# A change to a kernel

A Trainium2 kernel in Tile for eight cores. Each change is traced through the code before it is run; then its result is given, and at the end why.

## The inputs

From the reference program:

~~~python
D_MODEL = 1024
BATCH = 1
SEQ = 1024
DEPTH = 1
GRID_W = 64
CTX_LEN = 256
MIX_W = D_MODEL
F_GROUPS = 4
F_DIM = D_MODEL // 8
FOURIER_W = F_GROUPS * F_DIM
GDN_HEADS = 4
GDN_DK = D_MODEL // 8
GDN_DV = D_MODEL // 8
QK_W = GDN_HEADS * GDN_DK
V_W = GDN_HEADS * GDN_DV
IN_W = FOURIER_W + 2 * QK_W + 2 * V_W + 4 * GDN_HEADS
SHORT_CONV = 3
CHUNK = 64
D_FF = ((8 * D_MODEL // 3 + 127) // 128) * 128
EPS = 1e-6
kernel_name = "hybrid_fourier_gdn_convglu_dit"
_drawn_inputs = setup_float32
def setup_float32(seed: int = 0) -> dict:
    key = jax.random.key(0)
    ks = jax.random.split(key, 20)
    f32 = jnp.float32
    def nrm(k, shape, s):
        return jax.random.normal(k, shape, f32) * s
    L = DEPTH
    x = nrm(ks[0], (BATCH, SEQ, D_MODEL), 1.0)
    c = nrm(ks[1], (BATCH, D_MODEL), 1.0)
    ctx = nrm(ks[2], (BATCH, CTX_LEN, D_MODEL), 1.0)
    c_ctx = nrm(ks[3], (D_MODEL,), 1.0)
    w_ada = nrm(ks[4], (L, D_MODEL, 6 * D_MODEL), 0.5 * D_MODEL ** -0.5)
    b_ada = nrm(ks[5], (L, 6 * D_MODEL), 0.02)
    g_pre_mix = 1.0 + nrm(ks[6], (L, D_MODEL), 0.1)
    g_post_mix = 1.0 + nrm(ks[7], (L, D_MODEL), 0.1)
    g_pre_ffn = 1.0 + nrm(ks[8], (L, D_MODEL), 0.1)
    g_post_ffn = 1.0 + nrm(ks[9], (L, D_MODEL), 0.1)
    w_in = nrm(ks[10], (L, D_MODEL, IN_W), D_MODEL ** -0.5)
    w_qkv_conv = nrm(ks[11], (L, SHORT_CONV, 2 * QK_W + V_W), SHORT_CONV ** -0.5)
    a_log = jnp.log(jax.random.uniform(ks[12], (L, 2, GDN_HEADS), f32, minval=1.0, maxval=16.0))
    dt = jnp.exp(jax.random.uniform(ks[13], (L, 2, GDN_HEADS), f32,
                                    minval=math.log(1e-3), maxval=math.log(1e-1)))
    dt_bias = dt + jnp.log(-jnp.expm1(-dt))
    g_gdn = 1.0 + nrm(ks[14], (L, GDN_DV), 0.1)
    w_fourier = nrm(ks[15], (L, F_GROUPS, F_DIM, F_DIM), F_DIM ** -0.5)
    w_out = nrm(ks[16], (L, MIX_W, D_MODEL), MIX_W ** -0.5)
    w_up = nrm(ks[17], (L, D_MODEL, 2 * D_FF), D_MODEL ** -0.5)
    w_dwc = nrm(ks[18], (L, 3, 3, D_FF), 1.0 / 3.0)
    w_down = nrm(ks[19], (L, D_FF, D_MODEL), D_FF ** -0.5)
    return {"x": x, "c": c, "ctx": ctx, "c_ctx": c_ctx, "w_ada": w_ada, "b_ada": b_ada,
            "g_pre_mix": g_pre_mix, "g_post_mix": g_post_mix, "g_pre_ffn": g_pre_ffn,
            "g_post_ffn": g_post_ffn, "w_in": w_in, "w_qkv_conv": w_qkv_conv, "a_log": a_log,
            "dt_bias": dt_bias, "g_gdn": g_gdn, "w_fourier": w_fourier, "w_out": w_out,
            "w_up": w_up, "w_dwc": w_dwc, "w_down": w_down}
def setup_float32(seed=0):
    import zlib
    import numpy as np
    out = dict(_drawn_inputs(seed))
    spreads = {}
    factors = {'ctx': 19.384, 'c_ctx': 21.404, 'g_gdn': 2.798}
    for name, (base, spread) in spreads.items():
        noise = np.random.default_rng([zlib.crc32(name.encode()), seed]).standard_normal(out[name].shape)
        drawn = base * np.exp(spread * noise) if base else spread * noise
        out[name] = __import__('jax').numpy.asarray(drawn.astype(out[name].dtype))
    for name, factor in factors.items():
        out[name] = (out[name] * factor).astype(out[name].dtype)
    return out
def setup_inputs():
    return {k: jnp.asarray(v).astype(jnp.bfloat16) for k, v in setup_float32(0).items()}
~~~

## The kernel

This version passes the check below. Parts that the changes do not touch are left out, as marked.

~~~python
import numpy as np
import ml_dtypes
from concourse import mybir
import concourse.bass as bass
BF = mybir.dt.bfloat16
F32 = mybir.dt.float32
ACT = mybir.ActivationFunctionType
ALU = mybir.AluOpType
G = [list(range(8))]
NC = 10
CT = (128, 128, 96)
LEVELS = (2, 4, 8, 16, 32, 64)
def input_shard_spec():
    return {
        "a_log": (None, "hbm", ("core_a", "core_b")),
        "dt_bias": (None, "hbm", ("core_a", "core_b")),
        "w_dwc": (None, None, None, ("core_a", "core_b", "hbm")),
    }
def _bf(a):
    return np.ascontiguousarray(a.astype(np.float32).astype(ml_dtypes.bfloat16))
def _constants():
    i = np.arange(128)
    ident = np.eye(128)
# ... lines 24 to 46 left out
    sel = np.zeros((32, 10, 128), np.float32)
# ... lines 48 to 52 left out
def kernel(tc, ins, outs):
    nc = tc.nc
    pid = nc.partition_id()
    hh = pid // 2
# ... lines 57 to 64 left out
    sel_d = nc.inline_tensor(sel_np, name="sel_c")
    mm = nc.tensor.matmul
    V, S, P = nc.vector, nc.scalar, nc.gpsimd
    ld = nc.sync.dma_start
    def T(pool, shape, dt=BF, name=None, tag="", bufs=None, offset=None):
        kw = {} if offset is None else {"offset": offset}
        return pool.tile(shape, dt, name=name, tag=tag or name, bufs=bufs, **kw)
    with tc.sbuf_pool(name="cp", bufs=1) as cp, tc.sbuf_pool(name="xp", bufs=1) as xp, \
            tc.sbuf_pool(name="hp", bufs=1) as hp, tc.sbuf_pool(name="wp", bufs=1) as wp, \
            tc.psum_pool(name="pp", bufs=8) as pp:
        def ps(name="ps"):
            return pp.tile([128, 512], F32, name=name, tag="ps")
# ... lines 77 to 81 left out
        mod2_all = T(cp, [2, 8, 256], BF, "mod2_all")
        u_my = T(cp, [128, 512], BF, "u_my")
        u_all = T(cp, [128, 8, 512], BF, "u_all")
        osend = T(cp, [128, 8, 128], BF, "osend")
        orecv = T(cp, [128, 8, 128], BF, "orecv")
        h2 = [T(cp, [128, 4, 128], BF, f"h2_{c}") for c in range(2)]
        h2_all = [T(cp, [128, 2, 8, 256], BF, f"h2_all{c}") for c in range(2)]
        uf = u_all[:].rearrange("p r f -> p (r f)")
        arecv = [uf[:, 1024 * c:1024 * c + 1024].rearrange("p (r t) -> p r t", r=8) for c in range(3)]
        absend = T(cp, [128, 8, 2], F32, "absend")
        abr = T(cp, [128, 8, 2], F32, "abr")
        rawr = [T(wp, [128, 8, 130], BF, f"rawr{t}", offset=30720 + 2080 * t) for t in range(3)]
        permt = T(cp, [128, 259], BF, "permt")
        perm, ident = permt[:, 0:128], permt[:, 128:256]
        cbf = T(cp, [128, cbf_np.shape[1]], BF, "cbf")
        cf = T(cp, [128, 256], F32, "cf")
        sel = T(cp, [32, 10, 128], BF, "sel")
        anti = cbf[:, 0:128]
        ccos, csin = cbf[:, 128:256], cbf[:, 256:384]
        maskadd = cbf[:, 384:640]
        m1 = cbf[:, 640:768]
        lvm = [cbf[:, 768 + 64 * k:832 + 64 * k] for k in range(6)]
        triu, onesf = cf[:, 0:128], cf[:, 128:256]
        onesb = T(cp, [128, 128], BF, "onesb")
        sm = T(cp, [128, 16], F32, "sm")
        V.memset(onesb[:], 1.0)
        V.memset(sm[:, 1:2], 1e-6)
        V.memset(sm[:, 0:1], -0.5)
        mhalf, eps = sm[:, 0:1], sm[:, 1:2]
        with tc.collective(replica_groups=G, shared_outs=[t[:] for t in [mod1_all, modc_all, mod2_all, u_all, orecv, abr] + rawr + h2_all], sems=20) as cc:
            sems = list(cc.sems)
            def allgather(dst, src):
                sem = sems.pop()
                n = cc.remote_dma_broadcast_einops(dst, src, remote_sem=sem, repeat="R p f -> S p R f")
                cc.wait_inc(sem, n, acquire=[dst])
            def alltoall(dst, src):
                sem = sems.pop()
                n = cc.remote_dma_broadcast_einops(dst, src, remote_sem=sem, rearrange="R p S f -> S p R f")
                cc.wait_inc(sem, n, acquire=[dst])
            c2r = T(cp, [128, 2, 8], BF, "c2r")
            ld(out=c2r[:, 0, :], in_=ins["c"][0].rearrange("(p k) -> p k", p=128))
            S.dma_start(out=c2r[:, 1, :], in_=ins["c_ctx"].rearrange("(p k) -> p k", p=128))
            S.activation(sm[:, 3:4], eps, ACT.Exp)
            wada1 = T(cp, [128, 8, 256], BF, "wada1")
            ld(out=wada1[:], in_=ins["w_ada"][0][:, bass.ds(pid * 256, 256)].rearrange("(p k) n -> p k n", p=128))
            ld(out=permt[:], in_=perm_d[bass.ds(pid, 1)].rearrange("o p f -> (o p) f"))
            brow = T(cp, [24, 2, 128], BF, "brow")
            ld(out=brow[0:16, 0, :], in_=ins["b_ada"][0][0:2048].rearrange("(t p) -> t p", p=128))
            ld(out=brow[16:24, 0, :], in_=ins["g_pre_mix"][0].rearrange("(t p) -> t p", p=128))
            xt = [T(xp, [128, 1024], BF, f"xt{c}", offset=2048 * c) for c in range(2)]
            xo = T(cp, [128, 1024], BF, "xo")
            xh = T(xp, [2, 1024], BF, "xh", offset=10336)
            ld(out=xo[:], in_=x[0][bass.ds(pid * 128, 128), :])
            for i, off in enumerate((1023, 128)):
                ld(out=xh[i:i + 1, :], in_=x[0][bass.ds((pid * 128 + off) % 1024, 1), :])
            for c in range(2):
                ld(out=xt[c][:], in_=ctx[0][bass.ds((dd * (1 - 2 * c) + c) * 128, 128), :])
            wab16 = T(cp, [128, 8, 16], BF, "wab16")
            P.dma_start(out=wab16[:], in_=w_in[0][:, 2560:2576].rearrange("(k p) n -> p k n", p=128))
            cw = T(cp, [128, 3, 3], BF, "cw")
            for j in range(3):
                P.dma_start(out=cw[:, :, j:j + 1], in_=ins["w_qkv_conv"][0][bass.ds(dd * (2 - 2 * j) + j, 1)].rearrange("o (t g p) -> p t (o g)", p=128, g=4)[:, :, bass.ds(hh, 1)])
            al = T(cp, [1, 2], BF, "al")
            P.dma_start(out=al[:, 0:1], in_=ins["a_log"][0])
            P.dma_start(out=al[:, 1:2], in_=ins["dt_bias"][0])
            ce = T(cp, [128, 2, 8], F32, "ce")
            c2 = T(cp, [128, 8, 2], BF, "c2")
            wq = T(wp, [128, 8, 3, 512], BF, "wq", offset=0)
            cst = T(cp, [128, 8, 256], BF, "cst")
            wf = T(cp, [128, 4, 128], BF, "wf")
            g8 = T(cp, [8, 256], BF, "g8")
            b2 = T(cp, [2, 256], BF, "b2")
            gg = T(cp, [128, 128], BF, "gg")
            dwr = T(cp, [9, 352], BF, "dwr")
            def more_loads(ts):
                for t in ts:
                    ld(out=wq[:, :, t, :], in_=w_in[0][:, 512 * (t + 1):512 * (t + 2)].rearrange("(k p) n -> p k n", p=128))
                if 0 in ts:
                    return
                ld(out=cf[:], in_=cf_d[:])
                ld(out=cbf[:], in_=cbf_d[:])
                ld(out=sel[:], in_=sel_d[:].rearrange("p (c t) -> p c t", c=10))
            def later_loads():
                ld(out=cst[:], in_=cs_d[bass.ds(pid, 1)].rearrange("o p (r n) -> (o p) r n", r=8))
                ld(out=wf[:], in_=ins["w_fourier"][0].rearrange("g m d -> m g d"))
                ld(out=brow[0:16, 1, :], in_=ins["b_ada"][0][3072:5120].rearrange("(t p) -> t p", p=128))
                ld(out=brow[16:24, 1, :], in_=ins["g_pre_ffn"][0].rearrange("(t p) -> t p", p=128))
                ld(out=g8[0:4, :], in_=ins["g_post_mix"][0].rearrange("(t n) -> t n", t=4))
                ld(out=g8[4:8, :], in_=ins["g_post_ffn"][0].rearrange("(t n) -> t n", t=4))
                ld(out=b2[:], in_=ins["b_ada"][0:1, bass.ds((pid // 4) * 2048 + pid * 256 + 2048, 256)].broadcast_to([2, 256]))
                ld(out=gg[:], in_=ins["g_gdn"][0:1, :].broadcast_to([128, 128]))
                ld(out=dwr[:], in_=ins["w_dwc"][0].rearrange("a b n -> (a b) n"))
                ld(out=wu[:], in_=w_in[0][:, 0:512].rearrange("(k p) n -> p k n", p=128))
                ld(out=wz[:], in_=w_in[0][:, 2048:2560].rearrange("(k p) n -> p k n", p=128))
                ld(out=wadac[:], in_=ins["w_ada"][0][:, bass.ds(pid * 256 + 3072, 256)].rearrange("(p k) n -> p k n", p=128))
                for k in range(8):
                    ld(out=wout[k][:], in_=ins["w_out"][0][k * 128:(k + 1) * 128, :])
                for t in (1, 0):
                    ld(out=wup[:, t], in_=ins["w_up"][0][:, bass.ds(pid * 352 + 2816 * t, 352)].rearrange("(k p) n -> p k n", p=128))
            bcol = T(cp, [128, 2, 24], F32, "bcol")
            A1 = T(cp, [128, 8, 2], F32, "A1")
            B1 = T(cp, [128, 8, 2], F32, "B1")
            ss = T(cp, [128, 16], F32, "ss")
            rs = T(cp, [128, 16], F32, "rs")
            junk = T(cp, [128, 1024], BF, "junk")
            junk2 = T(cp, [128, 1024], BF, "junk2")
            hT = T(hp, [128, 40, 256], BF, "hT", offset=0)[:, 0:8, :]
            hTo = T(cp, [128, 8, 130], BF, "hTo")
            hb = T(cp, [128, 8, 2], F32, "hb")
            wab = T(cp, [128, 8, 2], BF, "wab")
            permf = T(wp, [128, 128], F32, "permf", offset=28672)
            bias = T(cp, [128, 2], F32, "bias")
            nega = T(cp, [128, 1], F32, "nega")
            rawp = T(wp, [128, 3, 258], BF, "rawp", offset=24576)
            send = [T(xp, [128, 8, 130], BF, f"send{t}", offset=4096 + 2080 * t) for t in range(3)]
            cdg = T(cp, [128, 9, 128], BF, "cdg", tag="QD")
            cwf = T(cp, [128, 3, 3], F32, "cwf")
            kq = T(cp, [128, NC, 2, 128], BF, "kq")
            vT = T(cp, [128, NC, 128], BF, "vT")
            ET = T(wp, [128, NC, 256], BF, "ET", offset=43008)
            chunks = ((0, 256, 1), (256, 512, 259), (768, 512, 771))
            slot = [dd * (7 - 2 * i) + i for i in range(8)]
            def rstd(dst, src, n, w):
                p = dst.shape[0]
                V.tensor_scalar(dst, src, 1.0 / n, 1e-6, op0=ALU.mult, op1=ALU.add)
                P.tensor_tensor(dst, dst, mhalf[0:p].broadcast_to([p, w]), op=ALU.pow)
            def sumsq(src, col, act):
                p = src.shape[0]
                if act:
                    S.activation(junk[0:p], src, ACT.Square, accum_out=ss[0:p, col:col + 1])
                else:
                    V.scalar_tensor_tensor(junk2[0:p], src, 1.0, src, op0=ALU.mult, op1=ALU.mult, accum_out=ss[0:p, col:col + 1])
            def modulated(act, dst, src, kk, s):
                if act:
                    S.activation(dst, src, ACT.Identity, scale=A1[:, kk, s:s + 1], bias=B1[:, kk, s:s + 1])
                else:
                    V.tensor_scalar(dst, src, A1[:, kk, s:s + 1], B1[:, kk, s:s + 1], op0=ALU.mult, op1=ALU.add)
            ET_ = mybir.EngineType
            with tc.manual_schedule(engines={ET_.PE, ET_.Activation, ET_.DVE, ET_.SP}):
                for col in (0, 257):
                    V.memset(rawp[:, :, col:col + 1], 0.0)
                S.activation(ce[:], c2r[:], ACT.Exp, scale=-1.0)
                V.tensor_scalar(ce[:], ce[:], 1.0, None, op0=ALU.add)
                V.reciprocal(ce[:], ce[:])
                V.tensor_tensor(c2[:].rearrange("p k s -> p s k"), c2r[:], ce[:], op=ALU.mult)
                pm = ps("pm")
                for j in range(2):
                    for k in range(8):
                        mm(pm[:, 2 * j:2 * j + 2], wada1[:, k, j * 128:(j + 1) * 128], c2[:, k, :], start=k == 0, stop=k == 7)
                V.tensor_copy(mod1[:], pm[:, 0:4])
                allgather(mod1_all[:], mod1[:])
                sumsq(xo[:], 10, True)
                S.copy(wq[0:1, 0, 1, 0:1], junk[0:1, 0:1])
                more_loads((1, 0))
                pb = ps("pb")
                mm(pb[:, 0:24], brow[:, 0, :], ident[0:24, 0:24], start=True, stop=True)
                V.tensor_copy(bcol[:, 0, :], pb[:, 0:24])
                def warm1(n):
                    pwm = ps("pwm")
                    for i in range(n):
                        mm(pwm[:, 0:128], onesb[:], onesb[:], start=True, stop=True)
                warm1(30)
                sumsq(xh[:], 11, False)
                sumsq(xt[0][:], 0, True)
                sumsq(xt[1][:], 1, True)
                rstd(rs[:, 10:11], ss[:, 10:11], 1024, 1)
                rstd(rs[0:2, 11:12], ss[0:2, 11:12], 1024, 1)
                Pdo = T(cp, [128, 128], BF, "Pd", bufs=3)
                V.tensor_scalar(Pdo[:], ident, rs[:, 10:11], None, op0=ALU.mult)
                dh = T(cp, [2, 2], BF, "dh")
                V.tensor_scalar(dh[:], ident[0:2, 0:2], rs[0:2, 11:12], None, op0=ALU.mult)
                pto = [ps(f"pto{q}") for q in range(4)]
                for kk in range(8):
# ... lines 255 to 288 left out
                for t in range(2):
                    V.tensor_copy(wab[:, :, t:t + 1], wab16[:, :, bass.ds(dd * 4 + hh + 8 * t, 1)])
                V.tensor_copy(permf[:], perm)
                pal = pto[3][:, 256:258]
                mm(pal, onesb[0:1, :], al[:], start=True, stop=True)
                V.tensor_copy(bias[:], pal)
                S.activation(nega[:], bias[:, 0:1], ACT.Exp)
                def own(t):
                    for b in range(2):
                        pk = ps("pk")
                        for h in range(2):
                            for k in range(8):
                                mm(pk[:, 130 * h:130 * h + 130], wq[:, k, t, (2 * b + h) * 128:(2 * b + h + 1) * 128], hTo[:, k, :], start=k == 0, stop=k == 7)
                        dst = send[t][:, 4 * b:4 * b + 4, :].rearrange("p (h d) n -> p h d n", d=2)
                        srcv = pk[:, 0:260].rearrange("p (h n) -> p h n", h=2)
                        for d in range(2):
                            (S.copy if b else V.tensor_copy)(dst[:, :, d, :], srcv[:, :, ::-1] if d else srcv)
                    alltoall(rawr[t][:], send[t][:])
                own(1)
                pyr = ps("pyr")
                for c in range(2):
                    for k in range(8):
                        mm(pyr[:, 2 * c:2 * c + 2], hT[:, k, c * 128:(c + 1) * 128], wab[:, k, :], start=k == 0, stop=k == 7)
                for i in range(8):
                    mm(pyr[:, 4 + 2 * i:6 + 2 * i], permf[:], abr[:, bass.ds(slot[i], 1), :].rearrange("p o w -> p (o w)"), start=True, stop=True)
                y = T(cp, [128, 2, NC], F32, "y")
                abv = pyr[:, 0:20].rearrange("p (c w) -> p w c", w=2)
                V.tensor_copy(y[:, 0, :], abv[:, 0, :])
                V.tensor_scalar(y[:, 1, :], abv[:, 1, :], bias[:, 1:2], None, op0=ALU.add)
                ya = T(cp, [128, 2, NC], F32, "ya")
                S.activation(ya[:, 1, :], y[:, 1, :], ACT.Abs)
                S.activation(ya[:, 0, :], y[:, 0, :], ACT.Exp, scale=-1.0)
                S.activation(ya[:, 1, :], ya[:, 1, :], ACT.Exp, scale=-1.0)
                S.activation(ya[:, 1, :], ya[:, 1, :], ACT.Ln, bias=1.0)
                own(0)
                V.tensor_copy(cwf[:], cw[:])
                for t in (1, 0, 2):
                    for j in range(3):
                        V.tensor_scalar(cdg[:, 3 * t + j, :], ident, cwf[:, t, j:j + 1], None, op0=ALU.mult)
                own(2)
                def context(t):
                    pr = ps("pr")
                    for k in range(8):
                        mm(pr[:, 0:256], wq[:, k, t, bass.ds(hh * 128, 128)], hT[:, k, :], start=k == 0, stop=k == 7)
                    S.copy(rawp[:, t, 1:257], pr[:, 0:256])
                context(1)
                S.activation(sm[:, 4:5], ya[:, 1, 0:1], ACT.Exp)
                beta = T(cp, [128, NC], F32, "beta")
                V.tensor_scalar(beta[:], ya[:, 0, :], 1.0, None, op0=ALU.add)
                V.reciprocal(beta[:], beta[:])
                V.scalar_tensor_tensor(ya[:, 1, :], y[:, 1, :], 0.0, ya[:, 1, :], op0=ALU.max, op1=ALU.add)
                gv = T(cp, [128, NC], F32, "gv")
                V.tensor_scalar(gv[:], ya[:, 1, :], nega[:], -1.0, op0=ALU.mult, op1=ALU.mult)
                context(0)
                pgc = ps("pgc")
                mm(pgc[:, 0:NC], triu, gv[:], start=True, stop=True)
                mm(pgc[:, 16:16 + NC], onesf, gv[:], start=True, stop=True)
                context(2)
                wu = T(wp, [128, 8, 512], BF, "wu", offset=0)
                wz = T(wp, [128, 8, 512], BF, "wz", offset=8192)
                wadac = T(cp, [128, 8, 256], BF, "wadac", tag="wada1")
                wout = [T(xp, [128, 1024], BF, f"wout{k}", offset=2048 * k) for k in range(8)]
                wup = T(cp, [128, 2, 8, 352], BF, "wup")
                V.tensor_copy(cst[0:1, 0, 0:1], gv[0:1, 0:1])
                later_loads()
                gc = T(cp, [128, 2, 16], F32, "gc")
                V.tensor_copy(gc[:, :, 0:NC], pgc[:, 0:32].rearrange("p (a b) -> p a b", a=2)[:, :, 0:NC])
                gcc, gl = gc[:, 0, 0:NC], gc[:, 1, 0:NC]
                Rs = T(cp, [128, 3, NC], BF, "Rs")
                R1 = T(cp, [128, NC], F32, "R1")
                V.tensor_copy(Rs[:, 0, :], gcc)
                V.tensor_tensor(R1[:], gcc, Rs[:, 0, :], op=ALU.subtract)
                V.tensor_copy(Rs[:, 1, :], R1[:])
                V.tensor_tensor(R1[:], R1[:], Rs[:, 1, :], op=ALU.subtract)
                V.tensor_copy(Rs[:, 2, :], R1[:])
                prw = ps("prw")
                prb = prw[:].bitcast(BF)
                nc.tensor.transpose(prb[0:30, 0:128], Rs[:].rearrange("p s c -> p (s c)"), ident)
                Rr = T(cp, [30, 128], BF, "Rr")
                V.tensor_copy(Rr[:], prb[0:30, 0:128])
                cj = T(cp, [128, NC], F32, "cj")
                V.tensor_scalar(cj[:], gcc, -1.0, None, op0=ALU.mult)
                ex = T(cp, [128, 3, NC], F32, "ex")
                V.tensor_copy(ex[:, 0, :], gcc)
                V.tensor_tensor(ex[:, 1, :], gl, gcc, op=ALU.subtract)
                V.tensor_copy(ex[:, 2, :], gl)
                S.activation(ex[:], ex[:], ACT.Exp)
                V.tensor_scalar(ex[:, 0, :], ex[:, 0, :], -1.0, None, op0=ALU.mult)
                V.tensor_copy(sm[0:1, 5:6], hT[0:1, 0, 0:1])
            eqT = T(xp, [128, NC, 128], BF, "eqT", offset=16384)
            def decays(c):
                pe = ps("pe")
                mm(pe[:, 0:384], sel[0:30, c, :], Rr[:].unsqueeze(1).broadcast_to([30, 3, 128]), start=True, stop=False)
                mm(pe[:, 0:256], ident, maskadd, start=False, stop=True)
                S.activation(ET[:, c, :], pe[:, 0:256], ACT.Exp, bias=cj[:, c:c + 1])
                S.activation(eqT[:, c, :], pe[:, 256:384], ACT.Exp)
            sse = T(cp, [128, NC, 2], F32, "sse")
            prt = T(cp, [128, NC, 2], F32, "prt")
            cb = T(cp, [128, NC], F32, "cb")
            kd = T(cp, [128, NC], F32, "kd")
            V.memset(sm[:, 6:7], -0.5)
            V.memset(sm[:, 7:8], 0.5)
            expo = sm[:, 6:8]
            sq = T(cp, [128, NC, 2, 128], BF, "sq")
            def silu2(dst, src, tag, view=lambda a: a):
                th = T(cp, [128, 512], F32, "th", tag=tag)
                n = src.shape[-1]
                S.activation(th[:, 0:n], src, ACT.Tanh, scale=0.5)
                V.scalar_tensor_tensor(dst, view(th[:, 0:n]), 1.0, view(src), op0=ALU.add, op1=ALU.mult)
            def conv(ci):
                t0, n, r0 = chunks[ci]
                c0, c1 = t0 // 128, (t0 + n) // 128
                for t in (1, 0, 2):
                    if t != 1:
                        yield
                    pc = ps("pc")
                    if ci == 0:
                        for j in range(3):
                            mm(pc[:, 0:n], cdg[:, 3 * t + j, :], rawp[:, t, j:j + n], start=j == 0, stop=j == 2)
                    else:
                        for c in range(c0, c1):
                            for j in range(3):
                                mm(pc[:, (c - c0) * 128:(c - c0 + 1) * 128], cdg[:, 3 * t + j, :], rawr[t][:, bass.ds(slot[c - 2], 1), j:j + 128].rearrange("p o n -> p (o n)"), start=j == 0, stop=j == 2)
                    dst = vT[:, c0:c1, :] if t == 2 else kq[:, c0:c1, t, :]
                    silu2(dst, pc[:, 0:n], ("junk", "junk2")[(t + ci) % 2], lambda a: a.rearrange("p (c t) -> p c t", t=128))
                V.tensor_tensor(sq[:, c0:c1], kq[:, c0:c1], kq[:, c0:c1], op=ALU.mult)
            def norms(ci):
                t0, n, r0 = chunks[ci]
                c0, c1 = t0 // 128, (t0 + n) // 128
                pg = ps("pg")
                for c in range(c0, c1):
                    for w in range(2):
                        mm(pg[:, 2 * (c - c0) + w:2 * (c - c0) + w + 1], sq[:, c, w, :], onesb[:, 0:1], start=True, stop=True)
                pgv = pg[:, 0:2 * (c1 - c0)].rearrange("p (c w) -> p c w", w=2)
                V.tensor_scalar(sse[:, c0:c1, 1], pgv[:, :, 1], 0.25, 1e-6, op0=ALU.mult, op1=ALU.add)
                V.tensor_scalar(sse[:, c0:c1, 0], pgv[:, :, 0], 128.0, 512e-6, op0=ALU.mult, op1=ALU.add)
                V.reciprocal(cb[:, c0:c1], sse[:, c0:c1, 1])
                V.scalar_tensor_tensor(cb[:, c0:c1], cb[:, c0:c1], 0.25, beta[:, c0:c1], op0=ALU.mult, op1=ALU.mult)
                V.tensor_tensor(kd[:, c0:c1], ex[:, 1, c0:c1], cb[:, c0:c1], op=ALU.mult)
                P.tensor_tensor(prt[:, c0:c1, :], sse[:, c0:c1, :], expo.unsqueeze(1).broadcast_to([128, c1 - c0, 2]), op=ALU.pow)
            for _ in conv(0):
                pass
# ... lines 431 to 434 left out
            for c in range(2, 4):
                decays(c)
            norms(0)
            for i, _ in enumerate(conv(2)):
                if i == 0:
                    decays(4)
                    norms(1)
                else:
                    decays(5)
            pu = ps("pu")
            for k in range(8):
                mm(pu[:], hTo[:, k, 1:129], wu[:, k, :], start=k == 0, stop=k == 7)
            S.copy(u_my[:], pu[:])
            allgather(u_all[:], u_my[:])
            def front():
                norms(2)
                yield
                for c in range(6, NC):
                    decays(c)
                    yield
            GA = T(cp, [128, NC, 3, 128], BF, "GA")
            F = T(cp, [128, NC, 2, 128], BF, "F")
            QD = T(cp, [128, NC, 128], BF, "QD")
            UW = T(cp, [128, NC, 2, 128], BF, "UW", tag="sq")
            Xl = [T(hp, [128, NC, 128], BF, f"X{i}", offset=2560 * i) for i in range(6)]
            MT = T(hp, [128, NC, 128], BF, "MT", offset=15360)
            RT = T(hp, [128, NC, 128], BF, "RT", offset=17920)
            TT = T(cp, [128, NC, 128], BF, "TT")
            Tm = T(cp, [128, NC, 128], BF, "Tm")
            for i in range(6):
                P.memset(Xl[i][:], 0.0)
            def prep(c):
                pk = ps("pk")
                mm(pk[:, 0:256], kq[:, c, 1, :], kq[:, c, :, :], start=True, stop=True)
                V.scalar_tensor_tensor(GA[:, c, 1:3, :], pk[:, 0:256].rearrange("p (a b) -> p a b", a=2), cb[:, c:c + 1], ET[:, c, :].rearrange("p (a b) -> p a b", a=2), op0=ALU.mult, op1=ALU.mult)
                P.tensor_tensor(QD[:, c, :], kq[:, c, 0, :], eqT[:, c, :], op=ALU.mult)
                pkt = ps("pkt")
                pkb = pkt[:].bitcast(BF)
                nc.tensor.transpose(pkb[:, 0:128], kq[:, c, 1, :], ident)
                nc.tensor.transpose(pkb[:, 128:256], vT[:, c, :], ident)
                S.activation(F[:, c, 0, :], pkb[:, 128:256], ACT.Copy, scale=prt[:, c, 1:2])
                V.tensor_scalar(F[:, c, 1, :], pkb[:, 0:128], ex[:, 0, c:c + 1], None, op0=ALU.mult)
                S.activation(GA[:, c, 0, :], pkb[:, 0:128], ACT.Copy, scale=kd[:, c:c + 1])
            state, ready, done = [None], set(), [0]
            def scan(c):
                Sp = state[0]
                if c < NC - 1:
                    pst = ps("pst")
                    mm(pst[:, 0:128], GA[:, c, 0, :], UW[:, c, 0, :], start=True, stop=c == 0)
                    if c:
                        mm(pst[:, 0:128], MT[:, c, :], Sp[:], start=False, stop=True)
                    Sn = T(cp, [128, 128], BF, "Sn", bufs=3)
                    V.tensor_copy(Sn[:], pst[:, 0:128])
                    state[0] = Sn
                if c >= 2:
                    po = ps("po")
                    mm(po[:, 0:128], GA[:, c, 1, :], UW[:, c, 0, :], start=True, stop=False)
                    mm(po[:, 0:128], RT[:, c, :], Sp[:], start=False, stop=True)
                    i = c - 2
                    S.activation(osend[:, bass.ds(dd * (7 - 2 * i) + i, 1), :], po[:, 0:128].unsqueeze(1), ACT.Copy, scale=prt[:, c, 0:1])
            def batch(b0, nb, add):
                v3 = lambda t: t[:, b0:b0 + nb, :]
# ... lines 497 to 510 left out
                for lv, s in enumerate(LEVELS):
                    X = Xl[lv]
# ... lines 513 to 534 left out
                def uw(c):
                    puw = ps("puw")
                    for e in range(2):
                        mm(puw[:, 256 * e:256 * e + 256], TT[:, c + e, :], F[:, c + e, :, :], start=True, stop=True)
                    dst, srcv = UW[:, c:c + 2, :, :], puw[:].rearrange("p (c a b) -> p c a b", c=2, a=2)
                    (S.copy if c % 4 else V.tensor_copy)(dst, srcv)
                def mr(c):
                    pw = ps("pw")
                    for e in range(2):
                        mm(pw[:, 256 * e:256 * e + 256], UW[:, c + e, 1, :], GA[:, c + e, 0:2, :], start=True, stop=False)
                        mm(pw[:, 256 * e + 128:256 * e + 256], ident, QD[:, c + e, :], start=False, stop=True)
                    for e in range(2):
                        V.scalar_tensor_tensor(MT[:, c + e, :], ident, ex[:, 2, c + e:c + e + 1], pw[:, 256 * e:256 * e + 128], op0=ALU.mult, op1=ALU.add)
                    S.copy(RT[:, c:c + 2, :], pw[:].rearrange("p (c a b) -> p c a b", c=2, a=2)[:, :, 1, :])
                def go(c):
                    ready.update((c, c + 1))
                    while done[0] in ready:
                        scan(done[0])
                        done[0] += 1
                pairs = list(range(b0, b0 + nb, 2))
                uw(pairs[0])
                yield
                for i, c in enumerate(pairs):
                    if i + 1 < len(pairs):
                        uw(pairs[i + 1])
                    mr(c)
                    yield
                    if i:
                        go(pairs[i - 1])
                        yield
                go(pairs[-1])
            yTf = T(cp, [128, 4, 128], BF, "yTf")
            yTd = T(cp, [128, 4, 128], BF, "yTd")
            bc = T(cp, [128, 2, 1024], BF, "bc")
            A2 = T(cp, [128, 8], F32, "A2")
            B2 = T(cp, [128, 8], F32, "B2")
            zs = T(cp, [128, 512], BF, "zs")
            def filler():
                AB = T(cp, [128, 2, 512], BF, "AB", tag="junk2")
                for t, tab in ((0, ccos), (1, csin)):
                    pf = ps("pf")
                    mm(pf[:], tab, wf[:].rearrange("m g d -> m (g d)"), start=True, stop=True)
                    S.copy(AB[:, t, :], pf[:])
                    yield
                pmc = ps("pmc")
                for j in range(2):
                    for k in range(8):
                        mm(pmc[:, j:j + 1], wadac[:, k, j * 128:(j + 1) * 128], c2[:, k, 0:1], start=k == 0, stop=k == 7)
                V.tensor_copy(modc[:], pmc[:, 0:2])
                allgather(modc_all[:], modc[:])
                wadar = T(cp, [128, 8, 256], BF, "wadar", tag="wada1")
                ld(out=wadar[:], in_=ins["w_ada"][0][:, bass.ds((pid // 4) * 2048 + pid * 256 + 2048, 256)].rearrange("(p k) n -> p k n", p=128))
                yield
                pb2 = ps("pb2")
                mm(pb2[:, 0:24], brow[:, 1, :], ident[0:24, 0:24], start=True, stop=True)
                V.tensor_copy(bcol[:, 1, :], pb2[:, 0:24])
                yield
                for gi in range(4):
                    pl = ps("pl")
                    for r in range(8):
                        mm(pl[:, 0:256], u_all[:, r, gi * 128:(gi + 1) * 128], cst[:, r, :], start=r == 0, stop=r == 7)
                    cl = T(cp, [128, 256], BF, "cl", bufs=2)
                    V.tensor_copy(cl[:], pl[:, 0:256])
                    yield
                    py = ps("py")
                    mm(py[:, 0:128], AB[:, 0, gi * 128:(gi + 1) * 128], cl[:, 0:128], start=True, stop=False)
                    mm(py[:, 0:128], AB[:, 1, gi * 128:(gi + 1) * 128], cl[:, 128:256], start=False, stop=True)
                    V.tensor_copy(yTf[:, gi, :], py[:, 0:128])
                    yield
                pz = ps("pz")
                for k in range(8):
                    mm(pz[:], hTo[:, k, 1:129], wz[:, k, :], start=k == 0, stop=k == 7)
                    if k == 3:
                        yield
                silu2(zs[:], pz[:], "junk")
                zv = zs[:].rearrange("p (h e) -> p h e", h=4)
                V.scalar_tensor_tensor(zv, zv, 0.5, gg[:].unsqueeze(1).broadcast_to([128, 4, 128]), op0=ALU.mult, op1=ALU.mult)
                yield
                pm2 = ps("pm2")
                for k in range(8):
                    mm(pm2[0:2, 0:256], c2[:, k, 0:1].broadcast_to([128, 2]), wadar[:, k, :], start=k == 0, stop=k == 7)
                m2 = T(cp, [2, 256], F32, "m2")
                V.tensor_tensor(m2[:], pm2[0:2, 0:256], b2[:], op=ALU.add)
                pgt = ps("pgt")
                mm(pgt[0:2, 0:256], permt[0:8, 256:257].broadcast_to([8, 2]), g8[:], start=True, stop=True)
                V.tensor_tensor(mod2[:], m2[:], pgt[0:2, 0:256], op=ALU.mult)
                allgather(mod2_all[:], mod2[:])
                yield
                mcv = modc_all[:].rearrange("p r j -> p (r j)")
                V.tensor_tensor(B2[:], mcv[:, 0:8], bcol[:, 1, 0:8], op=ALU.add)
                V.tensor_tensor(A2[:], mcv[:, 8:16], bcol[:, 1, 8:16], op=ALU.add)
                V.scalar_tensor_tensor(A2[:], A2[:], 1.0, bcol[:, 1, 16:24], op0=ALU.add, op1=ALU.mult)
                yield
            gens = {"a": batch(0, 6, True), "front": front(), "b": batch(6, 4, False), "f": filler()}
            start = {"a": 0, "front": 0, "b": 7, "f": 8}
            rnd = 0
            while gens:
                for key in list(gens):
                    if rnd >= start[key]:
                        try:
                            next(gens[key])
                        except StopIteration:
                            del gens[key]
                rnd += 1
            alltoall(orecv[:], osend[:])
            wdn = [T(wp, [128, 3, 1024], BF, f"wdn{r}", offset=6144 * r) for r in range(8)]
            wd = ins["w_down"][0].rearrange("(r n) m -> n r m", r=8)
            late = (0, 1, 2)
            def load_down(r):
                ld(out=wdn[r][:, 0:2, :], in_=wd[0:256, r].rearrange("(c p) m -> p c m", p=128))
                ld(out=wdn[r][0:96, 2, :], in_=wd[256:352, r])
# ... lines 646 to 652 left out
            junk2 = T(cp, [128, 1024], BF, "junk2b", tag="Tm")
            osb = T(cp, [128, 512], BF, "osb", tag="u_my")
            x2 = T(cp, [128, 1024], F32, "x2", tag="kq")
            x2b = T(cp, [128, 1024], BF, "x2b", tag="junk2")
# ... lines 657 to 663 left out
            PT = 6
# ... lines 665 to 669 left out
            with tc.manual_schedule(engines={ET_.PE, ET_.Activation, ET_.DVE}):
                def gains(r):
                    pbc = ps("pbc")
                    mm(pbc[:], onesb[0:1, :], mod2_all[0:1, 2 * r:2 * r + 2, :], start=True, stop=True)
                    return pbc
                def keep_gain(r, pbc):
                    S.copy(bc[:, r // 2, (r % 2) * 512:(r % 2 + 1) * 512], pbc[:])
                def warm(n):
                    pwm = ps("pwm")
                    for i in range(n):
                        mm(pwm[:], ident, cst[:, 0:2, :], start=True, stop=True)
# ... lines 681 to 714 left out
                def scaled(parts, gain, col):
                    for i, (src, sl) in enumerate(parts):
                        sc = st[:, col + 1 + i % 2:col + 2 + i % 2]
                        S.activation(junk[:, sl], src, ACT.Square, accum_out=sc)
                        V.tensor_tensor(yg[:, sl], src, gain[:, sl], op=ALU.mult)
                        if i:
                            V.scalar_tensor_tensor(st[:, col:col + 1], sc, 1.0 / 1024, st[:, col:col + 1], op0=ALU.mult, op1=ALU.add)
                        else:
                            V.tensor_scalar(st[:, col:col + 1], sc, 1.0 / 1024, 1e-6, op0=ALU.mult, op1=ALU.add)
                        if i == len(parts) - 1:
                            P.tensor_tensor(st[:, col:col + 1], st[:, col:col + 1], mhalf, op=ALU.pow)
                        yield
# ... lines 727 to 731 left out
                def square(q):
                    S.activation(junk[:, quarter[q]], pys[q][:, 0:256], ACT.Square, accum_out=sp[:, 8 + q:9 + q])
                def square_yg(q):
                    S.activation(junk[:, quarter[q]], yg[:, quarter[q]], ACT.Square, accum_out=sp[:, q:q + 1])
                def gain_yg(q):
                    V.tensor_tensor(yg[:, quarter[q]], pys[q][:, 0:256], G1[:, quarter[q]], op=ALU.mult)
                def cross(q):
                    V.scalar_tensor_tensor(junk2[:, quarter[q]], yg[:, quarter[q]], 2.0 / 1024, xo[:, quarter[q]], op0=ALU.mult, op1=ALU.mult, accum_out=sp[:, 4 + q:5 + q])
# ... lines 740 to 802 left out
                    def part(t, qs):
                        for q in qs:
                            for hf in range(2):
                                for k in range(2):
                                    kk = 2 * q + k
                                    mm(banks[1 - t][hf][0:n, :], wup[:, t, kk, ct * 128:ct * 128 + n], h2_all[q // 2][:, q % 2, 4 * hf:4 * hf + 4, k * 128:(k + 1) * 128], start=kk == 0, stop=kk == 7)
# ... lines 809 to 818 left out
                def keep_val(ct, banks):
                    for hf in range(2):
                        S.copy(val[ct][0:CT[ct], hf, :], banks[hf][0:CT[ct], :])
                def view(t):
                    return t.rearrange("p (r w) -> p r w", w=64)
                def win(ct, hf, k):
                    return gp[ct][0:CT[ct], 8 * hf + k // 3:8 * hf + k // 3 + 8, k % 3:k % 3 + 64]
                def scale_tap(dst, ct, hf, k):
                    S.activation(view(dst), win(ct, hf, k), ACT.Copy, scale=dwc[0:CT[ct], ct, k:k + 1])
                def taps(ct, ks, first=None):
                    n = CT[ct]
                    for k in ks:
                        for hf in range(2):
                            acc = cacc[ct][0:n, hf, :]
                            V.scalar_tensor_tensor(view(acc), win(ct, hf, k), dwc[0:n, ct, k:k + 1], view(first[hf][0:n, :] if first else acc), op0=ALU.mult, op1=ALU.add)
                        first = None
                def pool_tap(ct, hf, k, old, slot):
                    n = CT[ct]
                    tmp = T(xp, [128, 512], F32, f"tmp{ct}{k}{hf}", offset=2048 * slot)
                    scale_tap(tmp[0:n, :], ct, hf, k)
                    P.tensor_tensor(cacc[ct][0:n, hf, :], old, tmp[0:n, :], op=ALU.add)
                def gate(ct, between=None):
                    n = CT[ct]
                    sgs = []
                    for hf in range(2):
                        sg = T(cp, [128, 512], BF, "sg", tag=("QD", "Tm")[hf])
                        S.activation(sg[0:n, :], cacc[ct][0:n, hf, :], ACT.Silu)
                        sgs.append(sg)
                    if between:
                        between()
                    for hf in range(2):
                        V.tensor_tensor(asend[ct][0:n, 4 * hf:4 * hf + 4, :], sgs[hf][0:n, :].rearrange("p (s t) -> p s t", s=4), val[ct][0:n, hf, :].rearrange("p (s t) -> p s t", s=4), op=ALU.mult)
                    alltoall(arecv[ct], asend[ct][:])
                accs = [ps(f"acc{i}") for i in range(3)]
                cols = [half[0], quarter[2], quarter[3]]
                def down(ct):
                    n = CT[ct]
                    for m in range(3):
                        w = cols[m].stop - cols[m].start
                        for r in range(8):
                            mm(accs[m][:, 0:w], arecv[ct][0:n, r, :], wdn[r][0:n, ct, cols[m]], start=ct == 0 and r == 0, stop=ct == 2 and r == 7)
# ... lines 860 to 897 left out
~~~

## The check

Each version is built for the chip and then run in the instruction-level simulator with its race detector on. The run must end, and the outputs must be finite and agree with the reference within bounds. A version can fail by a data race, a semaphore race, a deadlock, NaN or inf, wrong values, a read of memory that it has not written, or a refusal by the build. The simulator fills memory that was never written with NaN and refuses most reads of bytes that still belong to an earlier tile. Tile gives a tile its slot at its first write; tiles of one tag take their slots in the order in which the code first writes them, while other ready work may be reordered; a deadlock over slots is found when the kernel is built.

## Change 1, to the kernel above

~~~diff
--- before.py
+++ after.py
@@ -95,7 +95,7 @@
         perm, ident = permt[:, 0:128], permt[:, 128:256]
         cbf = T(cp, [128, cbf_np.shape[1]], BF, "cbf")
         cf = T(cp, [128, 256], F32, "cf")
-        sel = T(cp, [32, 10, 128], BF, "sel")
+        sel = T(cp, [128, 10, 128], BF, "sel")
         anti = cbf[:, 0:128]
         ccos, csin = cbf[:, 128:256], cbf[:, 256:384]
         maskadd = cbf[:, 384:640]
@@ -160,7 +160,7 @@
                     return
                 ld(out=cf[:], in_=cf_d[:])
                 ld(out=cbf[:], in_=cbf_d[:])
-                ld(out=sel[:], in_=sel_d[:].rearrange("p (c t) -> p c t", c=10))
+                ld(out=sel[0:32], in_=sel_d[:].rearrange("p (c t) -> p c t", c=10))
             def later_loads():
                 ld(out=cst[:], in_=cs_d[bass.ds(pid, 1)].rearrange("o p (r n) -> (o p) r n", r=8))
                 ld(out=wf[:], in_=ins["w_fourier"][0].rearrange("g m d -> m g d"))
@@ -185,11 +185,12 @@
             rs = T(cp, [128, 16], F32, "rs")
             junk = T(cp, [128, 1024], BF, "junk")
             junk2 = T(cp, [128, 1024], BF, "junk2")
-            hT = T(hp, [128, 40, 256], BF, "hT", offset=0)[:, 0:8, :]
+            hT = T(hp, [128, 8, 256], BF, "hT", offset=15360)
             hTo = T(cp, [128, 8, 130], BF, "hTo")
             hb = T(cp, [128, 8, 2], F32, "hb")
             wab = T(cp, [128, 8, 2], BF, "wab")
             permf = T(wp, [128, 128], F32, "permf", offset=28672)
+            Rr = T(cp, [128, 128], BF, "Rr")
             bias = T(cp, [128, 2], F32, "bias")
             nega = T(cp, [128, 1], F32, "nega")
             rawp = T(wp, [128, 3, 258], BF, "rawp", offset=24576)
@@ -218,12 +219,17 @@
                     V.tensor_scalar(dst, src, A1[:, kk, s:s + 1], B1[:, kk, s:s + 1], op0=ALU.mult, op1=ALU.add)
             ET_ = mybir.EngineType
             with tc.manual_schedule(engines={ET_.PE, ET_.Activation, ET_.DVE, ET_.SP}):
+                Xl = [T(hp, [128, NC, 128], BF, f"X{i}", offset=2560 * i) for i in range(6)]
+                V.memset(sel[:], 0.0)
+                V.memset(Rr[:], 0.0)
                 for col in (0, 257):
                     V.memset(rawp[:, :, col:col + 1], 0.0)
                 S.activation(ce[:], c2r[:], ACT.Exp, scale=-1.0)
                 V.tensor_scalar(ce[:], ce[:], 1.0, None, op0=ALU.add)
                 V.reciprocal(ce[:], ce[:])
                 V.tensor_tensor(c2[:].rearrange("p k s -> p s k"), c2r[:], ce[:], op=ALU.mult)
+                for i in range(6):
+                    V.memset(Xl[i][:], 0.0)
                 pm = ps("pm")
                 for j in range(2):
                     for k in range(8):
@@ -320,37 +326,17 @@
                 S.activation(ya[:, 0, :], y[:, 0, :], ACT.Exp, scale=-1.0)
                 S.activation(ya[:, 1, :], ya[:, 1, :], ACT.Exp, scale=-1.0)
                 S.activation(ya[:, 1, :], ya[:, 1, :], ACT.Ln, bias=1.0)
+                S.activation(sm[:, 4:5], ya[:, 0, 0:1], ACT.Exp)
                 own(0)
-                V.tensor_copy(cwf[:], cw[:])
-                for t in (1, 0, 2):
-                    for j in range(3):
-                        V.tensor_scalar(cdg[:, 3 * t + j, :], ident, cwf[:, t, j:j + 1], None, op0=ALU.mult)
-                own(2)
-                def context(t):
-                    pr = ps("pr")
-                    for k in range(8):
-                        mm(pr[:, 0:256], wq[:, k, t, bass.ds(hh * 128, 128)], hT[:, k, :], start=k == 0, stop=k == 7)
-                    S.copy(rawp[:, t, 1:257], pr[:, 0:256])
-                context(1)
-                S.activation(sm[:, 4:5], ya[:, 1, 0:1], ACT.Exp)
                 beta = T(cp, [128, NC], F32, "beta")
                 V.tensor_scalar(beta[:], ya[:, 0, :], 1.0, None, op0=ALU.add)
                 V.reciprocal(beta[:], beta[:])
                 V.scalar_tensor_tensor(ya[:, 1, :], y[:, 1, :], 0.0, ya[:, 1, :], op0=ALU.max, op1=ALU.add)
                 gv = T(cp, [128, NC], F32, "gv")
                 V.tensor_scalar(gv[:], ya[:, 1, :], nega[:], -1.0, op0=ALU.mult, op1=ALU.mult)
-                context(0)
                 pgc = ps("pgc")
                 mm(pgc[:, 0:NC], triu, gv[:], start=True, stop=True)
                 mm(pgc[:, 16:16 + NC], onesf, gv[:], start=True, stop=True)
-                context(2)
-                wu = T(wp, [128, 8, 512], BF, "wu", offset=0)
-                wz = T(wp, [128, 8, 512], BF, "wz", offset=8192)
-                wadac = T(cp, [128, 8, 256], BF, "wadac", tag="wada1")
-                wout = [T(xp, [128, 1024], BF, f"wout{k}", offset=2048 * k) for k in range(8)]
-                wup = T(cp, [128, 2, 8, 352], BF, "wup")
-                V.tensor_copy(cst[0:1, 0, 0:1], gv[0:1, 0:1])
-                later_loads()
                 gc = T(cp, [128, 2, 16], F32, "gc")
                 V.tensor_copy(gc[:, :, 0:NC], pgc[:, 0:32].rearrange("p (a b) -> p a b", a=2)[:, :, 0:NC])
                 gcc, gl = gc[:, 0, 0:NC], gc[:, 1, 0:NC]
@@ -361,11 +347,15 @@
                 V.tensor_copy(Rs[:, 1, :], R1[:])
                 V.tensor_tensor(R1[:], R1[:], Rs[:, 1, :], op=ALU.subtract)
                 V.tensor_copy(Rs[:, 2, :], R1[:])
+                V.tensor_copy(cwf[:], cw[:])
+                for t in (1, 0, 2):
+                    for j in range(3):
+                        V.tensor_scalar(cdg[:, 3 * t + j, :], ident, cwf[:, t, j:j + 1], None, op0=ALU.mult)
+                own(2)
                 prw = ps("prw")
                 prb = prw[:].bitcast(BF)
                 nc.tensor.transpose(prb[0:30, 0:128], Rs[:].rearrange("p s c -> p (s c)"), ident)
-                Rr = T(cp, [30, 128], BF, "Rr")
-                V.tensor_copy(Rr[:], prb[0:30, 0:128])
+                V.tensor_copy(Rr[0:30, :], prb[0:30, 0:128])
                 cj = T(cp, [128, NC], F32, "cj")
                 V.tensor_scalar(cj[:], gcc, -1.0, None, op0=ALU.mult)
                 ex = T(cp, [128, 3, NC], F32, "ex")
@@ -374,11 +364,25 @@
                 V.tensor_copy(ex[:, 2, :], gl)
                 S.activation(ex[:], ex[:], ACT.Exp)
                 V.tensor_scalar(ex[:, 0, :], ex[:, 0, :], -1.0, None, op0=ALU.mult)
-                V.tensor_copy(sm[0:1, 5:6], hT[0:1, 0, 0:1])
+                def context(t):
+                    pr = ps("pr")
+                    for k in range(8):
+                        mm(pr[:, 0:256], wq[:, k, t, bass.ds(hh * 128, 128)], hT[:, k, :], start=k == 0, stop=k == 7)
+                    S.copy(rawp[:, t, 1:257], pr[:, 0:256])
+                context(1)
+                context(0)
+                context(2)
+                wu = T(wp, [128, 8, 512], BF, "wu", offset=0)
+                wz = T(wp, [128, 8, 512], BF, "wz", offset=8192)
+                wadac = T(cp, [128, 8, 256], BF, "wadac", tag="wada1")
+                wout = [T(xp, [128, 1024], BF, f"wout{k}", offset=2048 * k) for k in range(8)]
+                wup = T(cp, [128, 2, 8, 352], BF, "wup")
+                V.tensor_copy(cst[0:1, 0, 0:1], gv[0:1, 0:1])
+                later_loads()
             eqT = T(xp, [128, NC, 128], BF, "eqT", offset=16384)
             def decays(c):
                 pe = ps("pe")
-                mm(pe[:, 0:384], sel[0:30, c, :], Rr[:].unsqueeze(1).broadcast_to([30, 3, 128]), start=True, stop=False)
+                mm(pe[:, 0:384], sel[:, c, :], Rr[:].unsqueeze(1).broadcast_to([128, 3, 128]), start=True, stop=False)
                 mm(pe[:, 0:256], ident, maskadd, start=False, stop=True)
                 S.activation(ET[:, c, :], pe[:, 0:256], ACT.Exp, bias=cj[:, c:c + 1])
                 S.activation(eqT[:, c, :], pe[:, 256:384], ACT.Exp)
@@ -441,11 +445,6 @@
                     norms(1)
                 else:
                     decays(5)
-            pu = ps("pu")
-            for k in range(8):
-                mm(pu[:], hTo[:, k, 1:129], wu[:, k, :], start=k == 0, stop=k == 7)
-            S.copy(u_my[:], pu[:])
-            allgather(u_all[:], u_my[:])
             def front():
                 norms(2)
                 yield
@@ -456,13 +455,10 @@
             F = T(cp, [128, NC, 2, 128], BF, "F")
             QD = T(cp, [128, NC, 128], BF, "QD")
             UW = T(cp, [128, NC, 2, 128], BF, "UW", tag="sq")
-            Xl = [T(hp, [128, NC, 128], BF, f"X{i}", offset=2560 * i) for i in range(6)]
             MT = T(hp, [128, NC, 128], BF, "MT", offset=15360)
             RT = T(hp, [128, NC, 128], BF, "RT", offset=17920)
             TT = T(cp, [128, NC, 128], BF, "TT")
             Tm = T(cp, [128, NC, 128], BF, "Tm")
-            for i in range(6):
-                P.memset(Xl[i][:], 0.0)
             def prep(c):
                 pk = ps("pk")
                 mm(pk[:, 0:256], kq[:, c, 1, :], kq[:, c, :, :], start=True, stop=True)
@@ -570,6 +566,12 @@
             B2 = T(cp, [128, 8], F32, "B2")
             zs = T(cp, [128, 512], BF, "zs")
             def filler():
+                pu = ps("pu")
+                for k in range(8):
+                    mm(pu[:], hTo[:, k, 1:129], wu[:, k, :], start=k == 0, stop=k == 7)
+                S.copy(u_my[:], pu[:])
+                allgather(u_all[:], u_my[:])
+                yield
                 AB = T(cp, [128, 2, 512], BF, "AB", tag="junk2")
                 for t, tab in ((0, ccos), (1, csin)):
                     pf = ps("pf")
@@ -626,7 +628,7 @@
                 V.scalar_tensor_tensor(A2[:], A2[:], 1.0, bcol[:, 1, 16:24], op0=ALU.add, op1=ALU.mult)
                 yield
             gens = {"a": batch(0, 6, True), "front": front(), "b": batch(6, 4, False), "f": filler()}
-            start = {"a": 0, "front": 0, "b": 7, "f": 8}
+            start = {"a": 0, "front": 0, "b": 7, "f": 3}
             rnd = 0
             while gens:
                 for key in list(gens):
~~~

### Trace

1. The diff in order.
   - `sel` grows from 32 to 128 partitions, and its load writes `sel[0:32]`.
   - `hT` becomes [128, 8, 256] at hp offset 15360. `Rr` is created early as [128, 128].
   - Inside the manual schedule, `Xl` is created and zeroed on Vector, and `sel` and `Rr` are zeroed there too.
   - The dummy Exp into `sm[:, 4:5]` moves before `own(0)` and reads `ya[:, 0, 0:1]` where it read `ya[:, 1, 0:1]`.
   - The beta, gv, pgc and gc work moves up; `cdg` and `own(2)` follow it; the contexts and `later_loads()` go last. The read of `hT` into `sm[0:1, 5:6]` goes.
   - `decays` contracts over 128 rows.
   - The `pu` product and its gather move into `filler`, which starts at round 3.
   - The Pool memsets of `Xl` and the later creation of `Xl` go.

2. The hp bytes. One X tile is 10*128*2 = 2560 bytes, so X0 is 0..2560, X3 is 7680..10240 and X5 is 12800..15360. `hT` is 8*256*2 = 4096 bytes, 15360..19456. `MT` is 15360..17920 and `RT` 17920..20480. Can an early memset of X hit a live `hT`? No: X ends where `hT` begins. `MT` and `RT` do overlap `hT`, but they are written in `batch`, after the last `hT` read in `context(2)`, and Tile makes that write wait for the readers. The removed one-element Vector copy computed nothing used in the printed lines.

3. `sel` and `Rr`. `V.memset(sel[:], 0.0)` writes 128 rows and the load in `more_loads` then writes rows 0 to 31. The call that reaches it is in left-out lines, because `more_loads((1, 0))` returns at `if 0 in ts`. The printed `memset` is at the head of the block, so the load is traced later and ordered behind it as a write after a write. `Rr` is zeroed, then `V.tensor_copy(Rr[0:30, :], prb[0:30, 0:128])` fills 30 rows. Could rows 30 to 127 bring NaN into the product? Both operands hold 0.0 there: rows 32 up of `sel` by memset, rows 30 and 31 of `Rr` by memset. The sum equals the 30-row sum. Shapes: stationary [128, 128], moving [128, 3, 128] = 384 columns, inside a bank.

4. The moved beta and gv block. `beta` reads `ya[:, 0, :]` = exp(-y), written by an earlier Activation line. `gv` reads `ya[:, 1, :]` after the Ln and `nega`, both earlier. `triu, onesf` come from `cf`, loaded by `more_loads`. Tile supplies the waits. Every new first read has an earlier writer.

5. PSUM in the new order: two `pk` of `own(0)`, `pgc`, two `pk` of `own(2)`, `prw`, three `pr`. Does one tile stay open while eight more are first written? `pgc` is read by the `gc` copy before `own(2)`; `prw` by the `Rr` copy before `context(1)`. Each tile's readers stand before the eighth next tile in each in-order queue, so no cycle over slots arises here.

6. The late loads. `wu` (wp 0..8192) and `wz` (8192..16384) cover `wq` (0..24576), whose last readers are the contexts, now directly in front. `wout` covers xp 0..16384, over `xt`, `send` (4096..10336) and `xh`; the readers of all of these stand before. `cst[0:1, 0, 0:1]` is written by Vector from `gv` and then overwritten by the load, ordered as a write after a write.

7. `filler`. At round 3 it emits `pu`, the copy to `u_my`, the gather and a yield. The first read of `u_all` is in the `pl` loop, some rounds later in the same generator, and `cc.wait_inc(sem, n, acquire=[dst])` stands between. Each gather still pops its own semaphore, and the number of pops is unchanged, so 20 suffice as before. `AB` takes tag junk2 at round 4; the last `silu2` users of that tag are in `conv(2)`, before the generators start. The order of pops shifts equally on all cores.

8. The dummy Exp, by value. Before, its input was ln(1+exp(-|y|)), between 0 and 0.69, giving at most 2. Now it is exp(-y), so the line computes exp(exp(-y)). That exceeds fp32 when exp(-y) > 88.7, which is y < -4.49. Can column 0 reach this? `abv` is `"p (c w) -> p w c"`, and columns 0 and 1 of c come from `hT`, the context tokens. So column 0 is the first context chunk of 128 tokens.

9. The size of y there. `c_ctx` is scaled by 21.404. Its SiLU is about zero on the negative half, so its rms is about 21.4*0.707 = 15. `w_ada` has spread 0.5*1024^-0.5, so each modulation value has spread about 0.5*15 = 7.5. With the gain 1+scale of rms about 7.6 on a normalised row and `w_in` of spread 1024^-0.5, the logit varies over tokens by about 7.6. The shift adds a per-head constant of spread about 7.5. The factor on `ctx` itself is removed by the rms norm.

10. Trips: for a head with constant 0, a token at y = -4.49 lies 0.6 spreads below the mean, so about a quarter of 128 tokens, some 35, overflow. With a constant of +7.5, 1.6 spreads, about 7 do. Only a head near +16 or more escapes; eight heads (`dd`, `hh`) on eight cores cannot plausibly all do so. The first Exp is safe: y = -30 gives 1e13, and `beta` = 1/(1+1e13) is finite. So `sm[:, 4:5]` receives inf.

11. Does it spread? `sm[:, 4:5]` has no printed reader; `mhalf` and `eps` are columns 0 and 1, `expo` 6 and 7. So the outputs would stay finite. The value is nevertheless an inf produced by an instruction on the way, which the check's list of failures names ("NaN or inf"). Whether an unread scratch value is inspected is the remaining uncertainty.

12. Weighing. The layout, the zero rows, the slots and the moved gather all close on printed lines. What stays is the line `S.activation(sm[:, 4:5], ya[:, 0, 0:1], ACT.Exp)`: a double exponential of context logits spread over about ten, overflowing on every schedule. The forecast is that inf turns up at this instruction, well before any output; the chance of a pass rests on the value never being read.

Verdict before the run: it produces NaN or inf (chance of passing: 30 in 100).

### Result

The version produced NaN or inf.

~~~text
concourse.bass_interp.WorkerFailure: Worker process crashed during simulation: 1 (exit code 1), 2 (exit code 1), 3 (exit code 1), 4 (exit code 1), 6 (exit code 1), 7 (exit code 1), 8 (exit code 1)
Worker 1 raised bass_rust.NonfiniteError: dt.float32@ya_469_set:[[20, 128], [1, 1]]_acted has 63 nonfinite elements, 49.21875%
(The other workers' errors are in this exception's `raised`, and on stderr.)
~~~

## Trying a fix

Steps 8 to 11 found this. Worker 1's pattern `[[20, 128], [1, 1]]` on `ya` matches one column of 128 rows whose row step is 2*10; `_acted` points to the moved Exp's result, and 63/128 is 49.21875%. The unread destination was still inspected.

~~~diff
--- before.py
+++ after.py
@@ -327,5 +327,5 @@
                 S.activation(ya[:, 1, :], ya[:, 1, :], ACT.Exp, scale=-1.0)
                 S.activation(ya[:, 1, :], ya[:, 1, :], ACT.Ln, bias=1.0)
-                S.activation(sm[:, 4:5], ya[:, 0, 0:1], ACT.Exp)
+                S.activation(sm[:, 4:5], ya[:, 1, 0:1], ACT.Exp)
                 own(0)
                 beta = T(cp, [128, NC], F32, "beta")
~~~

The Exp stays before `own(0)` but reads the Ln result, between 0 and 0.69, so it gives at most 2. Ln is directly in front in the same queue, and Vector's later write of `ya[:, 1, :]` waits for this read. No tile or byte is added. The remaining risk is a fault hidden behind the stop, in the later placed tiles or the moved gather; the printed lines show none. Chance of passing: 85 in 100.

The patched version passed the check.

The pass confirms that a bounded operand cures the fault: the Exp really computes a finite value, and its earlier place stays. The patched version was not run on a chip. It gives up only the new operand, so Vector's later write of `ya[:, 1, :]` again waits for this read. That the destination is "unread" is a guess about left-out lines. No other printed Exp needs the same mending.

## Why change 1 failed

The deciding rule comes from the message: the simulator rejects a nonfinite activation result, whether or not it is read later. Before the change the dummy Exp read the Ln result, which kept its own result at 2 or below whatever the logits were.

On a chip the inf would sit in `sm[:, 4:5]`, which no printed line reads, so only the checker objects (not run).

The trace in hindsight. The forecast was right. Steps 8 to 10 decided it: the bound of 2 before, the limit y < -4.49, and the context column. Recounted, one remark is false and harmless: step 7 says that the order of pops shifts, but on the printed lines it stays as it was, since `u_all` still pops after the three `own` calls and before `modc_all`. The estimates of 35 and 7 tokens in step 10 were for assumed head constants; the reported worker had 63, which would fit a constant somewhat below -4. One worker, 5, is not listed as failing; why is not shown. The result settles the doubt of step 11: the scratch value is inspected where it is produced. Steps 3 and 4 relied on a left-out `more_loads` call, and step 11 on no left-out reader of `sm[:, 4:5]`. The patched version keeps the layout, the zero rows and the moved gather, and passes with them.

To carry over. When the operand of an activation changes, a dummy one included, work out the range of the value that the new operand holds at that point, scaled inputs included: an unread result can still fail the check.
